# A change to a kernel

A Trainium2 kernel in raw Bass. Each change is traced through the code before it is run; then its result is given, and at the end why.

## The inputs

From the reference program:

~~~python
D_MODEL = 2048
BATCH = 1
SEQ = 256
DEPTH = 1
HEAD_DIM = 64
N_Q_HEADS = 16
N_KV_HEADS = 4
ATTN_WIDTH = N_Q_HEADS * HEAD_DIM
KV_WIDTH = N_KV_HEADS * HEAD_DIM
WINDOW = 128
BLOCK = 128
RWKV_HEAD = 64
N_RWKV_HEADS = 16
RWKV_WIDTH = N_RWKV_HEADS * RWKV_HEAD
DECAY_LORA = 64
AAA_LORA = 64
MV_LORA = 32
GATE_LORA = 160
RWKV_GN_EPS = 64e-5
ATTN_COLS = ATTN_WIDTH + 2 * KV_WIDTH
SHIFT_WIDTH = 3 * RWKV_WIDTH + DECAY_LORA + AAA_LORA + GATE_LORA
IN_WIDTH = ATTN_COLS + SHIFT_WIDTH + 2 * D_MODEL
N_GROUPS = 4
EXPERTS_PER_GROUP = 8
N_EXPERTS = N_GROUPS * EXPERTS_PER_GROUP
TOP_K = 2
EXPERT_HIDDEN = D_MODEL // 4
MOE_BLOCK = 128
NORM_EPS = 1e-5
kernel_name = "hybrid_swa_rwkv7_hmoe"
~~~

The reference program's inputs, by name, type and shape:

~~~text
x: float32 [1, 256, 2048]
attn_norm_w: float32 [1, 2048]
w_in: float32 [1, 2048, 8992]
shift_mix: float32 [1, 3360]
attn_sinks: float32 [1, 16]
rwkv_w0: float32 [1, 1024]
rwkv_w_up: float32 [1, 64, 1024]
rwkv_a0: float32 [1, 1024]
rwkv_a_up: float32 [1, 64, 1024]
rwkv_g_up: float32 [1, 160, 1024]
rwkv_k_k: float32 [1, 1024]
rwkv_k_a: float32 [1, 1024]
rwkv_r_k: float32 [1, 16, 64]
rwkv_ln_w: float32 [1, 1024]
rwkv_ln_b: float32 [1, 1024]
vres_down: float32 [0, 2048, 32]
vres_mix: float32 [0, 32]
vres_up: float32 [0, 32, 1024]
vres_v0: float32 [0, 1024]
w_branch_a: float32 [1, 1024, 2048]
w_branch_b: float32 [1, 1024, 2048]
w_out: float32 [1, 2048, 2048]
ffn_norm_w: float32 [1, 2048]
router_group_w: float32 [1, 2048, 4]
router_group_b: float32 [1, 4]
router_expert_w: float32 [1, 2048, 32]
router_expert_b: float32 [1, 32]
expert_w_gate: float32 [1, 32, 2048, 512]
expert_w_up: float32 [1, 32, 2048, 512]
expert_w_down: float32 [1, 32, 512, 2048]
final_norm_w: float32 [2048]
~~~

## The kernel

This version passes the check below. Parts that the changes do not touch are left out, as marked.

~~~python
import concourse.bass as bass
from concourse import mybir
from contextlib import ExitStack
F32 = mybir.dt.float32
F32R = mybir.dt.float32r
I32 = mybir.dt.int32
ALU = mybir.AluOpType
ACT = mybir.ActivationFunctionType
AX = mybir.AxisListType
P = 128
TOK = 256
TT = TOK // P
D = 2048
KT = D // P
# ... lines 15 to 37 left out
SLOT = 4096
RING = 4
# ... lines 40 to 84 left out
HALF_PS = ("wl", "a", "cum", "ks", "vtr", "bon", "l", "lt", "mt", "at", "bt", "mv", "kt", "ua", "rb", "g", "f", "y0", "yy", "gt", "ynt")
# ... lines 86 to 101 left out
def hybrid_layer(nc, a, out):
    with ExitStack() as ctx:
# ... lines 104 to 106 left out
        def S(name):
            if name not in sems:
                sems[name] = ctx.enter_context(nc.semaphore(name))
            return sems[name]
        ring = sb("ring", [P, RING, SLOT])
# ... lines 112 to 129 left out
        rs = sb("rs", [P, 1280])
        ps = ctx.enter_context(nc.psum_tensor("ps", [P, 8, 512], F32))
        def over(stack, name, shape, dt=F32R):
            return stack.enter_context(nc.sbuf_tensor(name, shape, dt))
        with ExitStack() as early:
            over(early, "below_w", [P, 15104], F32)
            w3 = [over(early, f"w_{x}", [P, 3, 1024]) for x in ("hi", "lo")]
            w1 = [over(early, f"w4_{x}", [P, 1, 1024]) for x in ("hi", "lo")]
# ... lines 138 to 140 left out
        with ExitStack() as late:
            m_hi, m_lo = (over(late, f"m_{x}", [P, KT, TOK]) for x in ("hi", "lo"))
            over(late, "below_n", [P, 4096], F32)
            n_hi, n_lo = (over(late, f"n_{x}", [P, KT, TOK]) for x in ("hi", "lo"))
            over(late, "below_v", [P, 25344 - 20480], F32)
            v3 = [over(late, f"v_{x}", [P, 3, 1024]) for x in ("hi", "lo")]
        arena = sb("arena", [P, 17152 + 15360])
        def C(name, n=None, at=0):
            w = dict(CONST_COLS)[name]
            return cst[:, CC[name] + at:CC[name] + at + (n or w)]
# ... lines 151 to 154 left out
        def A(at, n):
            return arena[:, at:at + n]
# ... lines 157 to 166 left out
        yT = zT[:, 16:24, :]
        def U(i, n=1):
            return A(T0 + 1024 * i, 1024 * n)
        x_sb = U(4, 4).rearrange("p (a d) -> p a d", a=TT)
        x_raw = A(ZB, 4096).rearrange("p (a d) -> p a d", a=TT)
        junk = U(0, 4).rearrange("p (a d) -> p a d", a=TT)
        probs = U(0, 2).rearrange("p (h k) -> p h k", h=8)
        probsT = U(2, 2).rearrange("p (b h q) -> p b h q", b=2, h=8)
        qT = U(4, 2).rearrange("p (c t) -> p c t", c=8)
        kTa = A(T0 + 6144, 512).rearrange("p (c t) -> p c t", c=2)
        vA = A(T0 + 6656, 512).rearrange("p (a c) -> p a c", a=TT)
        gates = [[A(8192 + 1024 * (2 * b + g), 1024).rearrange("p (a n) -> p a n", a=TT) for g in range(2)] for b in range(2)]
        hfn = A(8192, 4096).rearrange("p (a d) -> p a d", a=TT)
        fout = A(0, 4096).rearrange("p (a d) -> p a d", a=TT)
# ... lines 181 to 187 stand in the diff
        OH = A(28928, 256)
        OHW = A(29184, 256)
        CTB = A(29440, 256)
        SGT = A(29696, 128)
        HIDT = A(29824, 128)
        FW = A(30464, 2048)
        fSG, fHID, fHT = A(4096, 1024), A(5120, 1024), A(6144, 1024)
        fhT = A(0, 4096).rearrange("p (k t) -> p k t", k=KT)
        gtmp = rs[:, 0:1024].rearrange("p (b n) -> p b n", b=2)
        zs = rs[:, 0:1024].rearrange("p (b n) -> p b n", b=4)
        gate_d = nc.dram_tensor("gate_spill", [P, TT, 2 * D], F32, kind="Internal").ap()
        w_in = a["w_in"][0]
        block = ctx.enter_context(nc.Block())
        def cols(c0, half, w):
            return w_in[:, c0:c0 + w].rearrange("(k p) n -> p k n", p=P)[:, 8 * half:8 * half + 8, :]
        def slot(n, w=512):
            return ring[:, n % RING, 0:8 * w].rearrange("p (k n) -> p k n", k=8)
# ... lines 205 to 210 left out
        def late_pieces(b):
            return [v3[x][:, b, :] for x in range(2)]
        PRODUCTS = ((0, 0), (0, 1), (1, 0))
        UZ, UQ, UL, UM, UO = 48, 24, 6, 32, 32
# ... lines 215 to 218 left out
        BLOCKS = ((0, 0), (0, 1), (1, 0), (1, 1), (0, 2), (0, 3), (1, 2), (1, 3))
# ... lines 220 to 222 left out
        def q_piece(x):
            c, q = NQ + x // 4, x % 4
            if x >= UQ + UL:
                c, q = divmod(x - UQ - UL, 4)
                return NG + c, ring[:, (NG + c) % RING, 1024 * q:1024 * q + 1024], lambda o: o
            if x >= UQ:
                h, t = divmod(x - UQ, 3)
                m = (128, 128, 32)[t]
                return NL + h, slot(NL + h, LORA_W)[:, :, 128 * t:128 * t + m], \
                    lambda o: o[:, 0:8 * m].rearrange("p (k n) -> p k n", k=8)
            if x < 16:
                return c, slot(c).rearrange("p k (a j n) -> p k a j n", a=2, j=4)[:, :, :, q, :], \
                    lambda o: o.rearrange("p (k a n) -> p k a n", k=8, a=2)
            if q < 2:
# ... lines 237 to 243 stand in the diff
        def q_buffer(x):
            return x % 3, 4 + UZ + x - 2 if x >= 3 else 4 + UZ - 4 + x + 1
        NZ = 0
        NQ = NZ + 12
        NL = NQ + 6
        NG = NL + 2
        NM = NG + 16
        NO = NM + 8
        NE = NO + 8
        UPG = 3 * GE
        EW = 2 * SLOT
        SLOT_LOADS = 16 * (NO // RING + 4)
        def place(n):
            p = n % 4
            if p % 2 == (p > 1):
                return A(12288 if p else 0, EW)
            return ring[:, 2:4, :].rearrange("p s n -> p (s n)") if p == 1 else ring[:, 0:2, :].rearrange("p s n -> p (s n)")
        def second_up(i):
            return FW if i == 0 else place(4)[:, 2048 * (i - 1):2048 * i]
        assert NM % RING == 0 and NO % RING == 0
        OUT_BANK = (2, 0, 4, 6)
        def by_row(ap):
            return ap.rearrange("s (k m) -> s m k", k=4)
# ... lines 267 to 276 stand in the diff
                if per or n >= RING:
                    sp.wait_ge(S("chunk_used"), turn * per + (n - RING + 1))
                sp.dma_start(dst, src).then_inc(S(f"slot_full{n % RING}"), 16)
            xv = a["x"][0].rearrange("(a p) d -> p a d", p=P)
            sp.dma_start(cst[:, 0:256], a["consts"][:, 0:256]).then_inc(S("ident_in"), 16)
            for t in range(TT):
                sp.dma_start(x_raw[:, t, :], xv[:, t, :]).then_inc(S(f"x_in{t}"), 16)
            zc = w_in.rearrange("(k p) n -> p k n", p=P)
            for c in range(4):
                load(NZ + c, slot(NZ + c), cols(Z0 + 512 * (c // 2), c % 2, 512))
            with sp.Fori(1, 3) as i:
                for c in range(4):
                    b, h = divmod(c, 2)
                    load(NZ + c, slot(NZ + c), zc[:, 8 * h:8 * h + 8, bass.ds(i * RW + (Z0 + 512 * b), 512)], turn=i, per=4)
# ... lines 291 to 308 left out
            for c in range(8):
                sp.wait_ge(S("chunk_used"), NM + 5 + c if c < 2 else NO + c - 1)
                sp.dma_start(ring[:, c % 2, :].rearrange("p (k n) -> p k n", k=8),
                             wo[:, 8 * (c % 2):8 * (c % 2) + 8, 512 * (c // 2):512 * (c // 2) + 512])\
                    .then_inc(S(f"slot_full{c % 2}"), 16)
                if 2 <= c < 6:
                    if c == 2:
                        sp.wait_ge(S("v_used"), UM)
# ... lines 317 to 321 left out
            def uload(i, expert, last_group=False):
                w = (eg, eu, ed)[i % 3][:, bass.ds(expert, 1), :].rearrange("p e n -> p (e n)")
                if last_group and i >= UPG - 3:
                    for ev, o, n in zip((("place1", "slot_full2"), ("slot_full0", "slot_full1", "up_last"),
                                         ("place3", "down_third", "down_last"))[i - UPG + 3],
                                        (0, SLOT, SLOT + 2048), (SLOT, 2048 if i >= UPG - 2 else SLOT, 2048)):
                        sp.dma_start(place(i)[:, o:o + n], w[:, o:o + n]).then_inc(S(ev), 16)
# ... lines 329 to 333 left out
            sp.wait_ge(S("v_used"), UM + UO)
# ... lines 335 to 361 left out
            with sp.If(over > 0):
                sp.wait_ge(S("unit_used"), UPG * GROUPS)
                with sp.Fori(0, NEXP) as e:
                    sp.wait_ge(S("fb_dn_ps"), e * 2 + 1)
                    for s in range(4):
                        w = (eg if s < 2 else eu)[:, bass.ds(e, 1), SLOT * (s % 2):SLOT * (s % 2) + SLOT]
                        sp.dma_start(ring[:, s, :], w.rearrange("p e n -> p (e n)")).then_inc(S("fb_up_in"), 16)
                    sp.wait_ge(S("fb_up_used"), e + 1)
                    for s in range(2):
                        w = a["expert_w_down"][0].rearrange("e (k p) n -> p e k n", p=P)[:, bass.ds(e, 1), 2 * s:2 * s + 2, :]
                        sp.dma_start(ring[:, s, :].rearrange("p (k n) -> p k n", k=2),
# ... lines 373 to 376 left out
        def _(pool):
# ... lines 378 to 380 left out
            for dst, src in ((sink[:, :], a["attn_sinks"][0].partition_broadcast(P)), (wua[0:64, :], a["rwkv_w_up"][0]),
# ... lines 382 to 385 left out
                pool.dma_start(dst, src).then_inc(S("small_in"), 16)
# ... lines 387 to 398 left out
            for nb in range(4):
                if nb == 2:
                    pool.dma_start(x_sb[:, :, :], a["x"][0].rearrange("(a p) d -> p a d", p=P)).then_inc(S("x2_in"), 16)
# ... lines 402 to 409 left out
        def _(pe):
# ... lines 411 to 413 left out
            def tp(o, i):
                return nc.tensor.transpose(o, i, C("ident")[0:i.shape[0], 0:i.shape[0]])
            def transposes(src, ev):
                for g in range(8):
                    t, kq = divmod(g, 4)
                    for q in range(4):
                        k = 4 * kq + q
                        last = tp(ps[:, g, 128 * q:128 * q + 128], src[:, t, 128 * k:128 * k + 128])
                    last.then_inc(S(ev), 1)
            pe.wait_ge(S("ident_in"), 16)
            pe.wait_ge(S("anorm_in"), 16)
            tp(ps[:, 7, 0:16], vrow[0:16, :]).then_inc(S("pro_ps"), 1)
            for g, (t, kq) in enumerate(BLOCKS):
                if kq == 0:
# ... lines 428 to 430 left out
                for q in range(4):
                    k = 4 * kq + q
                    last = tp(ps[:, g, 128 * q:128 * q + 128], x_raw[:, t, 128 * k:128 * k + 128])
# ... lines 434 to 436 left out
            tp(ps[:, 0, 0:NVEC], vrow[0:NVEC, :]).then_inc(S("pro_ps"), 1)
# ... lines 438 to 442 left out
            def unit(buf, out, ks, start, stop):
                hi, lo = pieces(buf)
                for n, k in enumerate(ks):
                    mm(out, hi[:, 128 * n:128 * n + 128], both(k), start=start and n == 0, stop=False)
                    last = mm(out[:, 0:TOK], lo[:, 128 * n:128 * n + 128], hf(0, k), start=False, stop=stop and n == 7)
# ... lines 448 to 460 left out
            for x in range(UQ):
# ... lines 462 to 471 left out
                else:
                    for k in range(4):
                        kk = 8 * h + 4 * (c - 2) + k
                        for t in range(TT):
                            for p, (w, y) in enumerate(PRODUCTS):
# ... lines 477 to 481 left out
            for y in range(UL):
# ... lines 483 to 485 left out
                hi, lo = pieces(q_buffer(UQ + y)[0])
                for k in range(8):
                    mm(ps[0:m, 4 + t, :], hi[:, m * k:m * k + m], both(8 * h + k), start=h == 0 and k == 0, stop=False)
                    last = mm(ps[0:m, 4 + t, 0:TOK], lo[:, m * k:m * k + m], hf(0, 8 * h + k),
                              start=False, stop=h == 1 and k == 7)
                last.then_inc(S("w_used"), 1)
            for y in range(UG):
# ... lines 493 to 496 left out
                hi, lo = pieces(q_buffer(UQ + UL + y)[0])
                for t in range(TT):
                    for i in range(2):
                        for p, (w, v) in enumerate(PRODUCTS):
                            last = mm(ps[:, GD_BANK[b] + t, :], hf(v, 2 * n + i, 128 * t, 128), (hi, lo)[w][:, 512 * i:512 * i + 512],
# ... lines 502 to 526 left out
            for u in range(4):
# ... lines 528 to 540 left out
                for kb in range(n + 1):
                    for h in range(8):
                        last = tp(pt[kb][:, h, :], probs[:, h, 128 * kb:128 * kb + 128])
# ... lines 544 to 564 left out
            for hh in range(HALVES):
# ... lines 566 to 603 left out
                for ci in range(2):
                    for j in range(HJ):
                        last = tp(ps[:, 2 + ci, 128 * j:128 * j + 128], yT[:, HJ * hh + j, 128 * ci:128 * ci + 128])
# ... lines 607 to 644 left out
                for ci in range(2):
                    for j in range(HJ):
                        last = tp(ps[:, ci, 128 * j:128 * j + 128], BT[:, j, 128 * ci:128 * ci + 128])
# ... lines 648 to 654 left out
                for ci in range(2):
                    for j in range(HJ):
                        last = tp(ps[:, 4 + ci, 128 * j:128 * j + 128], KTT[:, j, 128 * ci:128 * ci + 128])
# ... lines 658 to 758 left out
                for j in range(HJ):
                    for ci in range(2):
                        last = tp(ps[:, j // 2, 256 * (j % 2) + 128 * ci:256 * (j % 2) + 128 * ci + 128],
# ... lines 762 to 766 left out
            def late_unit(left, buf, bank, ks, start, stop):
                for t in range(TT):
                    for n, k in enumerate(ks):
                        for p, (w, x) in enumerate(PRODUCTS):
                            last = mm(ps[:, bank + t, :], left[x][:, k, 128 * t:128 * t + 128],
                                      late_pieces(buf)[w][:, 512 * n:512 * n + 512],
                                      start=start and n == 0 and p == 0, stop=stop and n == 1 and p == 2)
                last.then_inc(S("v_used"), 1)
            def n_transposes(nb):
# ... lines 776 to 778 left out
                for t in range(TT):
                    for q in range(4):
                        last = tp(ps[:, 4 + 2 * (nb % 2) + t, 128 * q:128 * q + 128],
                                  gates[nb % 2][0][:, t, 128 * q:128 * q + 128])
                    last.then_inc(S("mtr_ps"), 1)
            pe.wait_ge(S("m_lo_done"), 1)
            for y in range(UM):
                c, q = divmod(y, 4)
                nb, g = divmod(c, 2)
                if y == 4:
                    pe.wait_ge(S("m_lo_done"), 3)
                if q == 0 and nb:
                    pe.wait_ge(S(("m1_done", "m2_done")[g]), nb)
                pe.wait_ge(S("v_lo"), y + 1)
# ... lines 793 to 804 stand in the diff
                    pe.wait_ge(S("rw_scaled"), 1)
# ... lines 806 to 814 stand in the diff
                nb, h = divmod(c, 2)
                if x == 0:
                    pe.wait_ge(S("m1_done"), 4)
                if x == 8:
                    pe.wait_ge(S("m2_done"), 4)
# ... lines 820 to 834 stand in the diff
            mm(ps[:, 2, 32:64], C("ones"), AM[:, 0, :], start=False, stop=True).then_inc(S("pos_ps"), 1)
            mm(ps[:, 1, 0:32], C("ones"), AM[:, 0, :], start=True, stop=False)
            mm(ps[:, 1, 0:32], C("ones"), AM[:, 1, :], start=False, stop=True).then_inc(S("count_ps"), 1)
            def gather(q):
                for k in range(4):
                    for t in range(TT):
                        last = mm(ps[:, 4 + q, 128 * k:128 * k + 128],
                                  hfn[:, t, 512 * q + 128 * k:512 * q + 128 * k + 128], OH[:, 128 * t:128 * t + 128],
                                  start=t == 0, stop=t == 1)
                last.then_inc(S("gather_ps"), 1)
            def scatter(t, banks, onto=False, quarters=range(4), stop=True):
                for nb in quarters:
                    last = mm(ps[:, banks[nb], :], CTB[32 * nb:32 * nb + 32, 128 * t:128 * t + 128], YS[32 * nb:32 * nb + 32, :],
                              start=not onto, stop=stop, tile_position=(32 * nb, 0))
                last.then_inc(S("scatter_ps"), 1)
            def carried(t, nb, bank):
                mm(ps[:, bank, :], C("ident"), x_sb[:, t, 512 * nb:512 * nb + 512], start=True, stop=False)
# ... lines 852 to 857 left out
            def experts(g, first, last_group):
# ... lines 859 to 876 left out
                for j in range(GE):
# ... lines 878 to 903 left out
                    def up_wave(i):
                        if last_expert and i != 1:
                            ev, count = (("slot_full0", SLOT_LOADS), None, ("slot_full1", SLOT_LOADS), ("up_last", 0))[i]
                            pe.wait_ge(S(ev), count + 16)
# ... lines 908 to 912 left out
                    def counts():
                        pe.wait_ge(S("ohw_done"), g * 4 + (j + 1))
                        for t in range(TT):
                            last = tp(ps[:, 3, 128 * t:128 * t + 128], OHW[:, 128 * t:128 * t + 128])
# ... lines 917 to 972 left out
            with pe.If(over > 0):
                pe.wait_ge(S("tail_add"), 3)
                for b in range(8):
                    t, kq = divmod(b, 4)
                    for k in range(4 * kq, 4 * kq + 4):
                        last = tp(ps[:, b, 128 * (k % 4):128 * (k % 4) + 128], hfn[:, t, 128 * k:128 * k + 128])
                last.then_inc(S("fb_tp"), 1)
                pe.sem_inc(S("fb_dn_ps"), 1)
                with pe.Fori(0, NEXP) as e:
# ... lines 982 to 990 left out
                    for t in range(TT):
                        for k in range(4):
                            last = tp(ps[:, 4 + t, 128 * k:128 * k + 128], fHID[:, 512 * t + 128 * k:512 * t + 128 * k + 128])
# ... lines 994 to 996 left out
                    for t in range(TT):
                        for nb in range(4):
                            for k in range(4):
                                last = mm(ps[:, 4 * t + nb, :], fHT[:, 512 * t + 128 * k:512 * t + 128 * k + 128],
                                          ring[:, k // 2, 2048 * (k % 2) + 512 * nb:2048 * (k % 2) + 512 * nb + 512],
# ... lines 1002 to 1005 left out
        def _(act):
# ... lines 1007 to 1009 left out
            def rows(name, src, at=0, n=None):
                r = VEC[name] + at
                act.dma_start(vrow[r:r + n, 0:src.shape[-1]], src).then_inc(S("anorm_in" if name == "anorm" else "vec_in"), 16)
# ... lines 1013 to 1017 left out
            rows("mix", mixw[0:1, 3 * RW + 256:3 * RW + 288], at=2, n=1)
            rows("mix", mixw[0, 0:3 * RW].rearrange("(k p) -> k p", p=P), at=3, n=24)
# ... lines 1020 to 1024 left out
            def squares(src, dst, ev):
                for t in range(TT):
                    f(dst[:, t, :], src[:, t, :], ACT.Square, accum_out=rstd[:, t:t + 1]).then_inc(S(ev), 1)
            def h_split(g):
                t, kq = BLOCKS[g]
                o = (slice(0, P), slice(4 * kq, 4 * kq + 4), slice(128 * t, 128 * t + 128))
                act.wait_ge(S("ht_done"), g + 1)
                f(h_hi[o], hT[o], ACT.Copy).then_inc(S("h_hi_done"), 1)
            for t in range(TT):
                act.wait_ge(S(f"x_in{t}"), 16)
                f(junk[:, t, :], x_raw[:, t, :], ACT.Square, accum_out=rstd[:, t:t + 1]).then_inc(S("ss_done"), 1)
# ... lines 1036 to 1040 left out
            def z_rest(e, i):
# ... lines 1042 to 1044 left out
                f(zs[:, c % 4, :], ps[:, c, TOK:2 * TOK], ACT.Copy).then_inc(S("z_rest"), 1)
            def qk_rest(c):
                act.wait_ge(S("w_used"), 4 + UZ + (8 * (c // 4) + 4 + c % 4 if c < 8 else 16 + 4 + c - 8) + 1)
                f(qT[:, c, :] if c < 8 else kTa[:, c - 8, :], ps[:, c % 8, TOK:2 * TOK], ACT.Copy).then_inc(S("z_rest"), 1)
            def z_out(e, i):
# ... lines 1050 to 1052 left out
                f(zT[:, bass.ds(i * 8 + c, 1), :].rearrange("p a t -> p (a t)"), zs[:, c % 4, :], ACT.Copy,
                  scale=omm[:, bass.ds(i * 8 + 3 + c, 1)]).then_inc(S("za_done"), 1)
            def z_hi(x, i):
                n, src = z_piece(x)
# ... lines 1057 to 1059 left out
                f(pieces(x % 4)[0].rearrange("p (k n) -> p k n", k=8), src, ACT.Copy).then_inc(S("w_hi"), 1)
# ... lines 1061 to 1076 left out
            def lora_out(t):
# ... lines 1078 to 1080 left out
                f(zs[0:m, t, :], ps[0:m, 4 + t, TOK:2 * TOK], ACT.Copy).then_inc(S("z_rest"), 1)
                act.wait_ge(S("zs_done"), 5 + 24 + t + 1)
                f(lz[0:m, t, :], zs[0:m, t, :], ACT.Copy, scale=omm[0:m, t:t + 1]).then_inc(S("za_done"), 1)
# ... lines 1084 to 1098 left out
            for x in range(UX + LAG):
                if x < UX:
                    n, src, shape = q_piece(x)
# ... lines 1102 to 1105 left out
                    f(shape(pieces(buf)[0]), src, ACT.Copy).then_inc(S("w_hi"), 1)
# ... lines 1107 to 1111 left out
                elif e == UQ - 1:
                    act.wait_ge(S("w_used"), 4 + UZ + UQ)
                    for t in range(TT):
                        f(vA[:, t, :], ps[:, 2 + t, 0:KV_W], ACT.Copy, scale=rstd[:, 4 + t:5 + t]).then_inc(S("va_done"), 1)
                elif UQ + 3 <= e < UQ + UL:
                    lora_out(e - UQ - 3)
                elif e >= UQ + UL and (e - UQ - UL) % 8 == 7:
                    if e == UQ + UL + 7:
                        act.wait_ge(S("z_done"), 4 + 27)
                    gate_out()
                    gate_out()
            act.wait_ge(S("z_done"), 4 + 27)
            f(lz[0:64, 0, :], lz[0:64, 0, :], ACT.Tanh).then_inc(S("lora_done"), 1)
            f(lz[:, 1, :], lz[:, 1, :], ACT.Sigmoid).then_inc(S("lora_done"), 1)
# ... lines 1126 to 1137 stand in the diff
                if u:
                    gate_out()
                act.wait_ge(S("sm_done"), u + 1)
                f(probs[:, :, 0:w], probs[:, :, 0:w], ACT.Exp).then_inc(S("ex_done"), 1)
                f(aes[:, :], aes[:, :], ACT.Exp).then_inc(S("ex_done"), 1)
                if u == 3:
                    gate_out()
                act.wait_ge(S("pt_ps"), u + 1)
                for kb in range(n + 1):
                    f(probsT[:, kb, :, :], ps[:, 4 - 2 * kb:6 - 2 * kb, :].rearrange("p b (h q) -> p (b h) q", h=4),
                      ACT.Copy).then_inc(S("pt_done"), 1)
                act.wait_ge(S("pv_ps"), u + 1)
                f(attnT[:, 4 * hg:4 * hg + 4, 128 * n:128 * n + 128], ps[:, 0, :].rearrange("p (c q) -> p c q", c=4),
                  ACT.Copy).then_inc(S("pv_done"), 1)
            for hh in range(HALVES):
# ... lines 1153 to 1160 left out
                f(U(7), U(6), ACT.Square).then_inc(S("sq_done"), 1)
# ... lines 1162 to 1170 left out
                def byhead(dst, banks, ev):
                    f(dst, ps[:, banks:banks + 2, :].rearrange("p b (j h x) -> p (b j) h x", j=4, h=2), ACT.Copy)\
                        .then_inc(S(ev), 1)
# ... lines 1174 to 1178 left out
                act.wait_ge(S("half_ps"), half_at("at", hh))
                f(U(4, 2).rearrange("p (g x) -> p g x", g=16)[:, :, 64:128],
                  ps[:, 4:6, :].rearrange("p b (g x) -> p (b g) x", g=8), ACT.Copy).then_inc(S("at_done"), 1)
# ... lines 1182 to 1186 left out
                f(U(4, 2).rearrange("p (g x) -> p g x", g=16)[:, :, 0:64],
                  ps[:, 2:4, :].rearrange("p b (g x) -> p (b g) x", g=8), ACT.Copy).then_inc(S("mv_done"), 1)
                for lv in range(1, 6):
                    for hp in range(2):
# ... lines 1191 to 1195 left out
                        f(U(14)[:, 512 * hp:512 * hp + 512], ps[:, hp, :], ACT.Copy).then_inc(S("v1_done"), 1)
# ... lines 1197 to 1199 left out
                f(U(12, 2).rearrange("p (b n) -> p b n", b=4), ps[:, 2:6, :], ACT.Copy, scale=-1.0)\
                    .then_inc(S("ua_done"), 1)
                act.wait_ge(S("half_ps"), half_at("y0", hh))
                f(U(8).rearrange("p (b n) -> p b n", b=2), ps[:, 0:2, :], ACT.Copy).then_inc(S("y0_done"), 1)
                act.wait_ge(S("yc_done"), hh + 1)
                f(U(4), U(5), ACT.Square).then_inc(S("ysq_done"), 1)
# ... lines 1206 to 1209 left out
                else:
                    act.wait_ge(S("chunk_used"), NG + 16)
                    f(m_hi[:, 8:16, :], attnT, ACT.Copy).then_inc(S("m_hi_done"), 1)
                    v_hi(0)
                    gate_out()
                    f(m_hi[:, 0:4, :], yT[:, 0:4, :], ACT.Copy).then_inc(S("m_hi_done"), 1)
                    v_hi(1)
                    v_hi(2)
            act.wait_ge(S("y_done"), HALVES)
            assert gate_tile[0] == 16
            f(m_hi[:, 4:8, :], yT[:, 4:8, :], ACT.Copy).then_inc(S("m_hi_done"), 1)
            def n_hi_out(nb):
                for t in range(TT):
                    o, i = n_block(nb, t)
                    act.wait_ge(S("mtr_ps"), TT * nb + t + 1)
                    f(n_hi[o], i, ACT.Copy).then_inc(S("n_hi_done"), 1)
            def x2_squares(nb, t):
# ... lines 1227 to 1233 stand in the diff
                if 8 < y < UM + 8 and y % 8 == 5:
                    n_hi_out(y // 8 - 1)
                x = y - UM
                if x > 8 and x % 8 == 3:
                    x2_squares(x // 8 - 1, 0)
# ... lines 1239 to 1247 stand in the diff
            act.wait_ge(S("lg_ps"), 1)
            for q in range(4):
                for t in range(TT):
                    f(hfn[:, t, 512 * q:512 * q + 512].rearrange("q (k p) -> q k p", k=4),
                      x_sb[:, t, :].rearrange("q (p k) -> q k p", k=KT)[:, 4 * q:4 * q + 4, :],
                      ACT.Copy, scale=rstd[:, 4 + t:5 + t]).then_inc(S("hfn_done"), 1)
            act.wait_ge(S("rt_in"), 1)
            f(rs[:, 400:408], rs[:, 400:408], ACT.Exp).then_inc(S("rt_ex"), 1)
            act.wait_ge(S("rt_in"), 2)
            f(rs[:, 408:410], rs[:, 408:410], ACT.Exp).then_inc(S("rt_ex"), 1)
            act.wait_ge(S("flag_set"), 1)
            over = act.value_load(flag[0:1, 0:1], min_val=0, max_val=1)
            def experts(g, last_group=False):
                for j in range(GE):
                    act.wait_ge(S("unit_used"), g * UPG + (3 * j + 1))
                    f(by_row(GC), ps[:, 0, :].rearrange("s (m k) -> s m k", k=4), ACT.Copy).then_inc(S("gc_done"), 1)
                    act.wait_ge(S("ct_ps"), g * 4 + (j + 1))
                    f(CTB, ps[:, 3, 0:256], ACT.Copy).then_inc(S("ct_done"), 1)
# ... lines 1266 to 1270 left out
                    f(YS, ps[:, 2, :], ACT.Copy).then_inc(S("ys_done"), 1)
# ... lines 1272 to 1276 left out
            f(A(4096, 2048), ps[:, 4:8, :].rearrange("p b n -> p (b n)"), ACT.Square, accum_out=rstd[:, 0:1]).then_inc(S("tail_sq"), 1)
            act.wait_ge(S("ms_done"), 3)
            f(rstd[:, 2:3], rstd[:, 2:3], ACT.Sqrt).then_inc(S("rt_done"), 1)
            for h in range(2):
                act.wait_ge(S("tail_add"), h + 1)
                f(A(6144 + 1024 * h, 1024), x_sb[:, 1, 1024 * h:1024 * h + 1024], ACT.Square, accum_out=sspart[:, 4 + h:5 + h])\
# ... lines 1283 to 1285 left out
            def finish():
                for n in range(8):
# ... lines 1288 to 1290 left out
                    f(junk3, x_sb[:, t, 512 * nb:512 * nb + 512], ACT.Square, accum_out=sspart[:, 4 * t + nb:4 * t + nb + 1])\
# ... lines 1292 to 1296 left out
            with act.If(over > 0):
                with act.Fori(0, NEXP) as e:
# ... lines 1299 to 1303 left out
                    f(fHT.rearrange("p (b n) -> p b n", b=2), ps[:, 4:6, :], ACT.Copy).then_inc(S("fb_ht"), 1)
# ... lines 1305 to 1307 left out
        def _(dve):
# ... lines 1309 to 1313 left out
            def inv_rms(r, squared="ss_done", count=2):
                dve.wait_ge(S(squared), count)
                if r == 1:
                    step(v.tensor_reduce(rstd[:, 0:2], sspart.rearrange("p (t n) -> p t n", t=TT), AX.X, ALU.add))
                v.tensor_scalar(rstd[:, 2:4], rstd[:, 0:2], 1.0 / D, NORM_EPS, ALU.mult, ALU.add).then_inc(S("ms_done"), 1)
                dve.wait_ge(S("rt_done"), r + 1)
                step(v.reciprocal(rstd[:, 4:6], rstd[:, 2:4]))
            def block(g):
                t, kq = BLOCKS[g]
                return slice(0, P), slice(4 * kq, 4 * kq + 4), slice(128 * t, 128 * t + 128)
# ... lines 1324 to 1327 left out
            def h_rest(g):
                dve.wait_ge(S("h_hi_done"), g + 1)
                dve.wait_ge(S("ht_done"), g + 1)
                v.tensor_tensor(h_lo[block(g)], hT[block(g)], h_hi[block(g)].bitcast(F32), ALU.subtract)\
# ... lines 1332 to 1379 left out
            def z_lo(x, i):
                n, src = z_piece(x)
                hi, lo = (o.rearrange("p (k n) -> p k n", k=8) for o in pieces(x % 4))
                dve.wait_ge(S("w_hi"), i * 16 + (x + 1))
                v.tensor_tensor(lo, src, hi.bitcast(F32), ALU.subtract).then_inc(S("w_lo"), 1)
# ... lines 1385 to 1430 left out
            for x in range(UX + LAG):
                if x < UX:
                    n, src, shape = q_piece(x)
                    hi, lo = (shape(o) for o in pieces(q_buffer(x)[0]))
                    dve.wait_ge(S("w_hi"), UZ + x + 1)
                    v.tensor_tensor(lo, src, hi.bitcast(F32), ALU.subtract).then_inc(S("w_lo"), 1)
# ... lines 1437 to 1451 left out
            for u in range(4):
# ... lines 1453 to 1460 left out
                                                  in1=sc[:, h, 0:w], op0=ALU.mult, op1=ALU.add)
                step(last)
                step(v.tensor_reduce(amax[:, :], probs[:, :, 0:w], AX.X, ALU.max))
                step(v.tensor_tensor(amax[:, :], amax[:, :], sink[:, 8 * hg:8 * hg + 8], ALU.max))
                step(v.tensor_tensor(aes[:, :], sink[:, 8 * hg:8 * hg + 8], amax[:, :], ALU.subtract))
                v.tensor_tensor(probs[:, :, 0:w], probs[:, :, 0:w], rep(amax[:, :], w), ALU.subtract)\
                    .then_inc(S("sm_done"), 1)
                dve.wait_ge(S("ex_done"), 2 * u + 2)
                step(v.tensor_reduce(asum[:, :], probs[:, :, 0:w], AX.X, ALU.add))
                step(v.tensor_tensor(asum[:, :], asum[:, :], aes[:, :], ALU.add))
                step(v.reciprocal(asum[:, :], asum[:, :]))
                v.tensor_tensor(probs[:, :, 0:w], probs[:, :, 0:w], rep(asum[:, :], w), ALU.mult)\
                    .then_inc(S("pr_done"), 1)
            dve.wait_ge(S("pv_ps"), 4)
# ... lines 1475 to 1482 stand in the diff
                dve.wait_ge(S("m_hi_done"), hi_count)
                v.tensor_tensor(m_lo[:, rows, :], src, m_hi[:, rows, :].bitcast(F32), ALU.subtract).then_inc(S("m_lo_done"), 1)
            for hh in range(HALVES):
                def ch(ap):
                    return ap.rearrange("p (j t) -> p j t", j=HJ)
                def g16(ap):
                    return ap.rearrange("p (g x) -> p g x", g=16)
                c0 = HJ * hh
                zr, zk, zv = (zT[:, 8 * w + c0:8 * w + c0 + HJ, :] for w in range(3))
                AR = U(0, 2).rearrange("p (j w t) -> p j w t", j=HJ, w=2)
                if hh:
                    dve.wait_ge(S("y_done"), hh)
                v.tensor_tensor(ch(U(6)), zk, rep(vec("k_k", c0, HJ), TOK), ALU.mult).then_inc(S("kkr_done"), 1)
# ... lines 1496 to 1543 left out
                for lv in range(1, 6):
                    for w, ev in ((0, "w_ps"), (1, "wt_ps"))[lv == 5:]:
                        for hp in range(2):
                            dve.wait_ge(S(ev), (8, 10)[w] * hh + 2 * (lv - 1) + hp + 1)
# ... lines 1548 to 1552 left out
                            v.tensor_tensor(x, x, ps[:, 2 + 2 * w + hp, :], ALU.subtract)\
# ... lines 1554 to 1588 left out
                v.tensor_tensor(g16(U(5)), g16(Y), rep(gn[:, 0, :], 64), ALU.subtract).then_inc(S("yc_done"), 1)
# ... lines 1590 to 1601 left out
                if hh == 1:
                    m_rest(slice(8, 16), attnT, 1)
                    v_lo(0)
# ... lines 1605 to 1608 left out
                if hh == 1:
                    st.on(last)
                    v_lo(1)
# ... lines 1612 to 1619 left out
            v_lo(2)
            m_rest(slice(4, 8), yT[:, 4:8, :], 3)
            m_rest(slice(0, 4), yT[:, 0:4, :], 3)
            def n_lo_out(nb):
                for t in range(TT):
                    o, i = n_block(nb, t)
                    dve.wait_ge(S("n_hi_done"), TT * nb + t + 1)
                    v.tensor_tensor(n_lo[o], i, n_hi[o].bitcast(F32), ALU.subtract).then_inc(S("n_lo_done"), 1)
            def gated(c):
                nb, g = divmod(c, 2)
                b = nb % 2
                if g == 0:
                    dve.wait_ge(S(f"gate_in{b}"), nb // 2 * 32 + 32)
                dve.wait_ge(S("v_used"), 4 * c + 4)
                v.tensor_tensor(gates[b][g], gates[b][g], ps[:, 2 - 2 * g:4 - 2 * g, :], ALU.mult)\
                    .then_inc(S(("m1_done", "m2_done")[g]), 1)
                if g:
                    dve.wait_ge(S("m1_done"), nb + 1)
# ... lines 1638 to 1647 stand in the diff
                    gated(y // 4 - 1)
                if 8 < y < UM + 8 and y % 8 == 5:
                    n_lo_out(y // 8 - 1)
                x = y - UM
                if x == 4:
                    dve.wait_ge(S("rw_in"), 32)
                    v.tensor_tensor(rw, rw, rep(vec("fnk", 0, KT), 36), ALU.mult).then_inc(S("rw_scaled"), 1)
                    dve.wait_ge(S("x2_in"), 16)
                if x > 8 and x % 8 == 2:
# ... lines 1657 to 1665 stand in the diff
                return r.rearrange("p (a n) -> p a n", a=TT)
            AM, WT, POS, WOV = R(0, 32), R(64, 32), R(128, 32), R(192, 32)
            LG, GX, EX = R(256, 36), R(400, 4), rs[:, 408:410]
            GP, GR, GOH = rs[:, 416:448].rearrange("p (a m n) -> p a m n", a=TT, m=4), R(448, 4), R(456, 4)
            TM, EL = rs[:, 464:528].rearrange("p (a e g) -> p a e g", a=TT, e=8), R(528, 8)
            EP, ER = rs[:, 544:672].rearrange("p (a m n) -> p a m n", a=TT, m=8), R(672, 8)
            O1, O2, W8 = R(688, 8), R(704, 8), R(720, 8)
            GM, GS, M1, M2, W1, W2 = (rs[:, 736 + 2 * i:738 + 2 * i] for i in range(6))
            CNT, TMP = rs[:, 748:749], R(752, 32)
            slots = C("slot")
            dve.wait_ge(S("lg_ps"), 1)
            for t in range(TT):
                last = v.scalar_tensor_tensor(out=LG[:, t, :], in0=ps[:, 2 + t, 0:36], scalar=rstd[:, 4 + t:5 + t],
                                              in1=rbias[:, :], op0=ALU.mult, op1=ALU.add)
            step(last)
            gl = LG[:, :, 0:4]
            def beaten(out, pairs_, x, n, tie):
                shape = [P, TT, n, n]
                step(v.tensor_tensor(pairs_, x.unsqueeze(2).to_broadcast(shape), x.unsqueeze(3).to_broadcast(shape), ALU.subtract))
# ... lines 1685 to 1703 left out
            v.tensor_tensor(GX, gl, rep(GM, 4), ALU.subtract).then_inc(S("rt_in"), 1)
# ... lines 1705 to 1709 left out
            v.tensor_tensor(EX, M2, M1, ALU.subtract).then_inc(S("rt_in"), 1)
# ... lines 1711 to 1713 left out
            def one_hots(where):
                for t in range(TT):
                    o = OH[:, 128 * t:128 * t + 128].rearrange("p (j s) -> p j s", j=GE)
                    last = v.tensor_tensor(o, slots.unsqueeze(1).to_broadcast([P, GE, CAP]),
                                           rep(rs[:, where(128 + 32 * t)], CAP), ALU.is_equal)
                last.then_inc(S("oh_done"), 1)
            def weighted(where):
                for t in range(TT):
                    last = v.tensor_scalar(OHW[:, 128 * t:128 * t + 128].rearrange("p (n s) -> p n s", n=4),
                                           slots.unsqueeze(1).to_broadcast([P, 4, CAP]),
                                           rs[:, where(128 + 32 * t)], rs[:, where(64 + 32 * t)], ALU.is_equal, ALU.mult)
# ... lines 1725 to 1728 left out
            def added(t, banks, ev, quarters=range(4)):
                for nb in quarters:
                    xs = x_sb[:, t, 512 * nb:512 * nb + 512]
                    last = v.tensor_tensor(xs, xs, ps[:, banks[nb], :], ALU.add)
                last.then_inc(S(ev), 1)
            one_hots(lambda at: slice(at, at + GE))
# ... lines 1735 to 1737 left out
            def picked_weights():
# ... lines 1739 to 1750 left out
                weighted(lambda at: slice(at, at + 1))
            dve.wait_ge(S("flag_set"), 1)
            over = dve.value_load(flag[0:1, 0:1], min_val=0, max_val=1)
            def experts(g, first, last_group):
# ... lines 1755 to 1759 left out
                for j in range(GE):
# ... lines 1761 to 1773 left out
                    if j == 1 and not last_group:
                        one_hots(lambda at: bass.ds(g * GE + (at + GE), GE))
# ... lines 1776 to 1779 left out
                    if not (last_group and j == GE - 1):
                        weighted(lambda at: bass.ds(g * GE + (at + j + 1), 1))
# ... lines 1782 to 1785 left out
            def last_ms(turn, t):
                dve.wait_ge(S("tail_sq"), 3 + 4 * t + 4 if turn else 1 + 2 * t)
                if turn:
                    step(v.tensor_reduce(rstd[:, t:t + 1], sspart[:, 4 * t:4 * t + 4], AX.X, ALU.add))
                elif t:
                    step(v.tensor_reduce(rstd[:, 1:2], sspart[:, 4:6], AX.X, ALU.add))
# ... lines 1792 to 1795 left out
            def last_scale(turn, t, h):
                o = slice(1024 * h, 1024 * h + 1024)
                y = x_sb[:, t, o] if turn or t else ps[:, 4 + 2 * h:6 + 2 * h, :].rearrange("p b n -> p (b n)")
# ... lines 1799 to 1814 left out
            with dve.If(over > 0):
                for nb in range(4):
                    last = v.tensor_copy(x_sb[:, 0, 512 * nb:512 * nb + 512], ps[:, 4 + nb, :])
# ... lines 1818 to 1820 left out
                for b in range(8):
                    t, kq = divmod(b, 4)
                    last = v.tensor_tensor(fhT[:, 4 * kq:4 * kq + 4, 128 * t:128 * t + 128],
                                           ps[:, b, :].rearrange("p (k t) -> p k t", k=4),
                                           rep(vec("fnorm", 4 * kq, 4), 128), ALU.mult)
                last.then_inc(S("fb_acc"), 1)
                with dve.Fori(0, NEXP) as e:
                    dve.wait_ge(S("fb_sg"), e + 1)
                    for w, src, ev in ((0, fSG, "fb_silu"), (1, fHID, "fb_hid")):
                        if w:
                            dve.wait_ge(S("fb_silu"), e + 1)
                        for t in range(TT):
                            o = slice(512 * t, 512 * t + 512)
                            last = v.tensor_tensor(fHID[:, o], src[:, o], ps[:, 2 * w + t, :], ALU.mult)
                        last.then_inc(S(ev), 1)
                    for t in range(TT):
                        dve.wait_ge(S("fb_dn_ps"), e * 2 + (t + 2))
                        xs = x_sb[:, t, :].rearrange("p (b n) -> p b n", b=4)
                        v.scalar_tensor_tensor(out=xs, in0=ps[:, 4 * t:4 * t + 4, :],
                                               scalar=rs[:, bass.ds(e + (192 + 32 * t), 1)], in1=xs,
# ... lines 1841 to 1864 left out
~~~

## The check

Each version is built for the chip and then run in the instruction-level simulator with its race detector on. The run must end, and the outputs must be finite and agree with the reference within bounds. A version can fail by a data race, a semaphore race, a deadlock, NaN or inf, wrong values, a read of memory that it has not written, or a refusal by the build. The simulator fills memory that was never written with NaN and refuses most reads of bytes that still belong to an earlier tile.

## Change 1, to the kernel above

~~~diff
--- before.py
+++ after.py
@@ -181,7 +181,7 @@
         hfT = A(8192, 4096).rearrange("p (k t) -> p k t", k=KT)
         rw = U(14)[:, 0:576].rearrange("p (k n) -> p k n", k=KT)
         junk3 = A(20480, 512)
-        sspart = rs[:, 1100:1108]
+        sspart = rs[:, 1100:1110]
         XS = A(25344, 2048).rearrange("p (k s) -> p k s", k=KT)
         YS = A(27392, 512)
         GC, UC = A(27904, 512), A(28416, 512)
@@ -237,7 +237,15 @@
                 return c, slot(c)[:, :, 128 * q:128 * q + 128], lambda o: o.rearrange("p (k n) -> p k n", k=8)
             return c, slot(c)[:, 4 * (q - 2):4 * (q - 2) + 4, KV_W:2 * KV_W], \
                 lambda o: o.rearrange("p (k n) -> p k n", k=4)
+        def last_piece(x):
+            i = x - (UM + UO - 8)
+            return i // 2 % 2, i % 2, i // 4
+        def v_view(x, ap):
+            return ap.rearrange("p (k n) -> p k n", k=4) if x >= UM + UO - 8 else ap
         def v_piece(x):
+            if x >= UM + UO - 8:
+                s, kq, h = last_piece(x)
+                return s, ring[:, s, :].rearrange("p (k n) -> p k n", k=8)[:, 4 * kq:4 * kq + 4, 256 * h:256 * h + 256]
             c = x // 4
             s = c % RING if x < UM else c % 2
             return s, ring[:, s, 1024 * (x % 4):1024 * (x % 4) + 1024]
@@ -267,10 +275,13 @@
         def n_block(nb, t):
             return (slice(0, P), slice(4 * nb, 4 * nb + 4), slice(128 * t, 128 * t + 128)), \
                 ps[:, 4 + 2 * (nb % 2) + t, :].rearrange("p (k t) -> p k t", k=4)
+        X2 = ((0, 512, 0), (512, 512, 0), (1024, 512, 0), (1536, 256, 0), (1792, 256, 256))
+        FT_BANK = (2, 0, 4, 0, 0)
         def hft_out(eng, copy, how, nb, t, ev):
+            at, w, o = X2[nb]
             eng.wait_ge(S("ft_ps"), 2 * nb + t + 1)
-            copy(hfT[:, 4 * nb:4 * nb + 4, 128 * t:128 * t + 128], ps[:, OUT_BANK[nb] + t, :].rearrange("p (k t) -> p k t", k=4),
-                 *how).then_inc(S(ev), 1)
+            copy(hfT[:, at // 128:(at + w) // 128, 128 * t:128 * t + 128],
+                 ps[:, FT_BANK[nb] + t, o:o + w].rearrange("p (k t) -> p k t", k=w // 128), *how).then_inc(S(ev), 1)
         @block.sync
         def _(sp):
             def load(n, dst, src, turn=0, per=0):
@@ -793,12 +804,23 @@
                 late_unit((m_hi, m_lo), y % 3, 2 - 2 * g, range(8 - 8 * g + 2 * q, 8 - 8 * g + 2 * q + 2), q == 0, q == 3)
                 if y > 8 and y % 8 == 2:
                     n_transposes(y // 8 - 1)
+            def last_unit(x):
+                s, kq, h = last_piece(UM + x)
+                for t in range(TT):
+                    for n in range(4):
+                        for p, (w, y) in enumerate(PRODUCTS):
+                            last = mm(ps[:, OUT_BANK[3] + t, 256 * h:256 * h + 256],
+                                      (n_hi, n_lo)[y][:, 8 * s + 4 * kq + n, 128 * t:128 * t + 128],
+                                      late_pieces((UM + x) % 3)[w][:, 256 * n:256 * n + 256],
+                                      start=s + kq == 0 and n == 0 and p == 0, stop=s + kq == 2 and n == 3 and p == 2)
+                last.then_inc(S("v_used"), 1)
             def hf_transposes(nb):
+                at, w, o = X2[nb]
                 for t in range(TT):
                     pe.wait_ge(S("x2_done"), 2 * nb + t + 1)
-                    for q in range(4):
-                        last = tp(ps[:, OUT_BANK[nb] + t, 128 * q:128 * q + 128],
-                                  x_sb[:, t, 512 * nb + 128 * q:512 * nb + 128 * q + 128])
+                    for q in range(w // 128):
+                        last = tp(ps[:, FT_BANK[nb] + t, o + 128 * q:o + 128 * q + 128],
+                                  x_sb[:, t, at + 128 * q:at + 128 * q + 128])
                     last.then_inc(S("ft_ps"), 1)
             def logits(nb):
                 if nb == 0:
@@ -806,9 +828,9 @@
                 pe.wait_ge(S("hft_act"), nb + 1)
                 pe.wait_ge(S("hft_dve"), nb + 1)
                 for t in range(TT):
-                    for k in range(4 * nb, 4 * nb + 4):
+                    for k in range(X2[nb][0] // 128, sum(X2[nb][0:2]) // 128):
                         last = mm(ps[:, 2 + t, 0:36], hfT[:, k, 128 * t:128 * t + 128], rw[:, k, :], start=k == 0, stop=k == KT - 1)
-                if nb == 3:
+                if nb == 4:
                     last.then_inc(S("lg_ps"), 1)
             for x in range(UO):
                 c, q = divmod(x, 4)
@@ -820,15 +842,22 @@
                 if x < 8 and x % 2 == 0:
                     pe.wait_ge(S("n_lo_done"), TT * (x // 2 + 1))
                 pe.wait_ge(S("v_lo"), UM + x + 1)
-                late_unit((n_hi, n_lo), (UM + x) % 3, OUT_BANK[nb], range(8 * h + 2 * q, 8 * h + 2 * q + 2), h == 0 and q == 0, h == 1 and q == 3)
+                if nb < 3:
+                    late_unit((n_hi, n_lo), (UM + x) % 3, OUT_BANK[nb], range(8 * h + 2 * q, 8 * h + 2 * q + 2), h == 0 and q == 0, h == 1 and q == 3)
+                else:
+                    last_unit(x)
                 if x == 2:
                     n_transposes(3)
                 if x > 8 and x % 8 == 2:
                     hf_transposes(x // 8 - 1)
                 if x > 8 and x % 8 == 5:
                     logits(x // 8 - 1)
-            hf_transposes(3)
-            logits(3)
+                if x == UO - 3:
+                    hf_transposes(3)
+                if x == UO - 2:
+                    logits(3)
+            hf_transposes(4)
+            logits(4)
             pe.wait_ge(S("picks"), 1)
             AM = rs[:, 0:64].rearrange("p (a e) -> p a e", a=TT)
             mm(ps[:, 2, 0:64], C("upper"), rs[:, 0:64], start=True, stop=False)
@@ -1126,12 +1155,12 @@
             f(lz[0:32, 2, :], lz[0:32, 2, :], ACT.Sigmoid).then_inc(S("lora_done"), 1)
             def v_hi(y):
                 s, src = v_piece(y)
-                if y % 4 == 0:
-                    c = y // 4
+                if y % 4 == 0 and y < UM + UO - 4 or y == UM + UO - 6:
+                    c = 15 if y == UM + UO - 6 else y // 4
                     act.wait_ge(S(f"slot_full{s}"), 16 * (NM // RING + (c // RING + 1 if y < UM else 3 + (c - 8) // 2)))
                 if y >= 3:
                     act.wait_ge(S("v_used"), y - 2)
-                f(late_pieces(y % 3)[0], src, ACT.Copy).then_inc(S("v_hi"), 1)
+                f(v_view(y, late_pieces(y % 3)[0]), src, ACT.Copy).then_inc(S("v_hi"), 1)
             for u in range(4):
                 n, hg = divmod(u, 2)
                 w = 128 * (n + 1)
@@ -1227,7 +1256,8 @@
                 act.wait_ge(S("x2_done"), 2 * nb + t + 1)
                 if nb or t:
                     act.wait_ge(S("sp_done"), TT * nb + t)
-                f(junk3, x_sb[:, t, 512 * nb:512 * nb + 512], ACT.Square, accum_out=sspart[:, 4 * t + nb:4 * t + nb + 1])\
+                at, w, o = X2[nb]
+                f(junk3[:, 0:w], x_sb[:, t, at:at + w], ACT.Square, accum_out=sspart[:, 5 * t + nb:5 * t + nb + 1])\
                     .then_inc(S("sp_done"), 1)
             for y in range(3, UM + UO):
                 v_hi(y)
@@ -1239,9 +1269,12 @@
                     x2_squares(x // 8 - 1, 1)
                 if x > 8 and x % 8 == 6:
                     hft_out(act, f, [ACT.Copy], x // 8 - 1, 0, "hft_act")
+            hft_out(act, f, [ACT.Copy], 3, 0, "hft_act")
             x2_squares(3, 0)
-            hft_out(act, f, [ACT.Copy], 3, 0, "hft_act")
             x2_squares(3, 1)
+            x2_squares(4, 0)
+            hft_out(act, f, [ACT.Copy], 4, 0, "hft_act")
+            x2_squares(4, 1)
             act.wait_ge(S("ms_done"), 2)
             f(rstd[:, 2:4], rstd[:, 2:4], ACT.Sqrt).then_inc(S("rt_done"), 1)
             act.wait_ge(S("rstd_done"), 1)
@@ -1475,8 +1508,8 @@
             def v_lo(y):
                 hi, lo = late_pieces(y % 3)
                 dve.wait_ge(S("v_hi"), y + 1)
-                v.tensor_tensor(lo, v_piece(y)[1], hi.bitcast(F32), ALU.subtract).then_inc(S("v_lo"), 1)
-                if y % 4 == 3:
+                v.tensor_tensor(v_view(y, lo), v_piece(y)[1], v_view(y, hi).bitcast(F32), ALU.subtract).then_inc(S("v_lo"), 1)
+                if y % 4 == 3 and y < UM + UO - 8 or y in (UM + UO - 3, UM + UO - 1):
                     dve.wait_ge(S("v_lo"), y + 1)
                     dve.sem_inc(S("chunk_used"), 1)
             def m_rest(rows, src, hi_count):
@@ -1638,10 +1671,11 @@
                     dve.wait_ge(S("m2_done"), nb + 1)
                     v.tensor_tensor(gates[b][0], gates[b][0], gates[b][1], ALU.add).then_inc(S("mg_done"), 1)
             def x2(nb):
-                dve.wait_ge(S("v_used"), UM + 8 * nb + 8)
+                at, w, o = X2[nb]
+                dve.wait_ge(S("v_used"), UM + (at + w) // 64)
                 for t in range(TT):
-                    xs = x_sb[:, t, 512 * nb:512 * nb + 512]
-                    v.tensor_tensor(xs, xs, ps[:, OUT_BANK[nb] + t, :], ALU.add).then_inc(S("x2_done"), 1)
+                    xs = x_sb[:, t, at:at + w]
+                    v.tensor_tensor(xs, xs, ps[:, OUT_BANK[min(nb, 3)] + t, o:o + w], ALU.add).then_inc(S("x2_done"), 1)
             for y in range(3, UM + UO):
                 v_lo(y)
                 if y >= 6 and y <= UM + 2 and y % 4 == 2:
@@ -1657,9 +1691,12 @@
                     x2(x // 8 - 1)
                 if x > 8 and x % 8 == 6:
                     hft_out(dve, v.tensor_copy, [], x // 8 - 1, 1, "hft_dve")
-            x2(3)
+                if x == UO - 2:
+                    x2(3)
             hft_out(dve, v.tensor_copy, [], 3, 1, "hft_dve")
-            inv_rms(1, "sp_done", 8)
+            x2(4)
+            hft_out(dve, v.tensor_copy, [], 4, 1, "hft_dve")
+            inv_rms(1, "sp_done", 10)
             dve.sem_inc(S("rstd_done"), 1)
             def R(at, n, w=None):
                 r = rs[:, at:at + TT * n]
~~~

### Trace

1. Hunks in order.
   - `sspart` widens to `rs[:, 1100:1110]`.
   - `last_piece`, `v_view` and `v_piece` give the last eight weight units a [P,4,256] view of ring slots 0 and 1.
   - `X2`, `FT_BANK` and `hft_out` cut the fourth column block into two of 256, with transposes in banks 0 and 1.
   - `last_unit` writes banks 6 and 7 in column halves.
   - `hf_transposes` and `logits` get five turns, and the fourth moves into the loop at x=29 and x=30.
   - `v_hi` changes its `slot_full` waits. `x2_squares` uses 5t+nb. The ACT tail is extended.
   - `v_lo` moves the `chunk_used` increments. `x2` gets new counts. The DVE loop runs `x2(3)` at x=30, then `x2(4)`, and `inv_rms` waits for 10.

2. Pieces. UM=32 and UO=32, so the last eight are y=56..63 with i=y-56. The (s,kq,h) values are (0,0,0), (0,1,0), (1,0,0), (1,1,0), (0,0,1), (0,1,1), (1,0,1), (1,1,1). The ring slot is loaded as `(k n)` with k=8 and n=512, so `[:, 4*kq:4*kq+4, 256*h:256*h+256]` is 4x256=1024 elements, the size of a late piece. `last_unit` pairs piece row n with left index `8*s+4*kq+n`. That covers 0..15 once for each h, and the values are right.

3. Slot waits. y=56 waits `slot_full0` with c=14: 3+6//2=6. y=58 is the first piece with s=1, and it waits `slot_full1` with c=15: 3+7//2=6. y=60 and y=62 reread slots that are already full. Could a slot be released early? `chunk_used` rises at y=61, the last reader of slot 0, and at y=63, the last reader of slot 1. The total stays at two for chunks 14 and 15. `v_lo(y)` follows `v_hi(y)` by `wait_ge(S("v_hi"), y + 1)`, so ACT has read as well. This closes.

4. Accumulation flags. `start` is true at i=0 and again at i=4, in the same bank 6+t. Does the second start destroy the first half? The Trainium skill's PSUM page says `first_mm` clears bits over the bank and leaves data alone. Half 0 received its last matmul at i=3, so nothing adds to it later. Its values stay, and half 1 accumulates from i=4 through i=7. This closes.

5. Counts of `x2`. (at+w)/64 gives 8, 16, 24, 28, 32. Half 0 is complete when x=24..27 are done, at `v_used` = 60. Half 1 is complete at 64. `x2_done` ends at 10, and `ft_ps`, `hft_act` and `hft_dve` end at 10, 5 and 5.

6. Deadlock at the tail.
   - PE runs unit 29, then `logits(2)` waiting for `hft_act` and `hft_dve` >= 3. ACT and DVE supply them at x=30.
   - DVE needs `v_lo(62)`, hence `v_hi(62)`, which waits for `v_used` >= 60, already reached by unit 27.
   - DVE then runs `x2(3)`, and PE passes `hf_transposes(3)` on `x2_done` 7 and 8.
   - PE runs unit 30, whose piece is ready, then `logits(3)` waits for `hft_act` 4 and `hft_dve` 4. ACT gets there after `v_hi(63)` (`v_used` >= 61, from unit 28) and DVE after `v_lo(63)`.
   - Unit 31 follows, then `x2(4)` at 64, transposes 4, both copies and `logits(4)`. No cycle appears.

7. PSUM use by the moved transposes. `FT_BANK[3]` and `FT_BANK[4]` are banks 0 and 1, at columns 0 and 256. Earlier use of these banks was block 1, whose copies finished before `logits(1)` at x=21 or later on PE. Transposes 4 write columns 256:512 while copies 3 might read 0:256 of the same bank. PE passed `logits(3)` first, which waits for both copies. This closes by the `hft_act` and `hft_dve` waits at nb+1=4.

8. Banks 6 and 7. `x2(3)` reads `ps[:, OUT_BANK[min(nb, 3)] + t, o:o + w]`, that is banks 6 and 7, columns 0:256, on DVE. From x=28 onward PE writes `ps[:, OUT_BANK[3] + t, 256:512]`, again banks 6 and 7. Is the read ordered against units 28 and 29?
   - The wait in `x2(3)` is `v_used` >= 32+28=60, which only unit 27 must satisfy.
   - DVE arrives after `v_lo(62)`. That needs `v_hi(62)`, whose wait is `act.wait_ge(S("v_used"), y - 2)` = 60, unit 27 again.
   - `hft_out(2,1)`, just before it on DVE, waits for `ft_ps` 6, incremented after unit 26 on PE.
   - In the other direction, unit 28 waits for `v_lo` 61 and unit 29 for `v_lo` 62. Neither needs `x2(3)`. PE first meets `x2_done` 7 in `hf_transposes(3)`, which stands after unit 29.
   So units 28 and 29 are unordered with `x2(3)`. Only units 30 and 31 are held behind it.

9. Does the column split protect the access? The Trainium skill's PSUM page states that a TensorE write and a VectorE read in one bank and quadrant at the same time collide even at disjoint columns. Both accesses span all 128 partitions, so all quadrants coincide.
   The overlap is also plausible in time. After unit 27, ACT copies 1024 elements, DVE subtracts 1024 and copies one 512 block, and then `x2(3)` begins. Units 28 and 29 hold 48 matmuls of 256 columns, several microseconds of PE work. Before the change, `x2(3)` ran after `v_used` 64, with no further matmul into banks 6 and 7 in that phase.

10. `x2(4)` reads banks 6 and 7 after count 64, when every unit is finished. This is ordered.

11. Statistics. `x2_squares` writes 5t+nb, so columns 0..9 all get a write, and `inv_rms` reduces `(t n)` with n=5 after `sp_done` 10. ACT increments that ten times: six in the loop and four after. The width `junk3[:, 0:w]` matches. Whether columns 1108 and 1109 carry another name stands in lines left out. The printed users of `rs` stop below 1100.

12. Weighing. Values, counts and slot releases close. The one open fault is step 8: the DVE read of banks 6 and 7 in `x2(3)` has nothing ordering it against the PE writes of units 28 and 29 to the same banks. The byte ranges are disjoint, so the failure depends on the bank rule being enforced by bank, as step 9 describes. The forecast is a PSUM bank conflict between `x2(3)` and `last_unit(28)` or `last_unit(29)`.

Verdict before the run: it fails with a data race (chance of passing: 27 in 100).

### Result

The version failed with a data race.

~~~text
PsumBankConflict: PSUM bank conflict (core 0): DVE READ(ps) and the earlier PE WRITE(ps) both use PSUM bank 6, partitions 0-31, and nothing orders them: the earlier instruction is PE instruction #4641 and engine DVE is only synchronized with PE instructions through #4612.
Prior Instruction I-4939 :  PE Matmult out=[dt.float32@ps_set+3328:[[4096, 128], [1, 256]]] in=[dt.float32r@v_hi_set+1280:[[3072, 128], [1, 256]], dt.float32r@n_lo_set+1280:[[4096, 128], [1, 128]]] start_tensor_calc=False stop_tensor_calc=False tile_size=(128, 128) tile_position=(0, 0) 
Current Instruction I-8794 : DVE TensorTensor wait:S[v_used]>=60 out=[dt.float32@arena_set+22784:[[32512, 128], [1, 256]]] in=[dt.float32@arena_set+22784:[[32512, 128], [1, 256]], dt.float32@ps_set+3072:[[4096, 128], [1, 256]]] op=AluOpType.add  update:S[x2_done]++1
~~~

## Trying a fix

Step 8 found it: `x2(3)`, waiting for `v_used` 60, reads bank 6 from +3072, unordered with PE #4641, unit 29's write at +3328. Writing the second half into idle banks 0 and 1 avoids holding PE; both small transposes must then move to banks 4 and 5.

~~~diff
--- before.py
+++ after.py
@@ -277,5 +277,6 @@
                 ps[:, 4 + 2 * (nb % 2) + t, :].rearrange("p (k t) -> p k t", k=4)
         X2 = ((0, 512, 0), (512, 512, 0), (1024, 512, 0), (1536, 256, 0), (1792, 256, 256))
-        FT_BANK = (2, 0, 4, 0, 0)
+        X2_BANK = OUT_BANK + (0,)
+        FT_BANK = (2, 0, 4, 4, 4)
         def hft_out(eng, copy, how, nb, t, ev):
             at, w, o = X2[nb]
@@ -810,5 +811,5 @@
                     for n in range(4):
                         for p, (w, y) in enumerate(PRODUCTS):
-                            last = mm(ps[:, OUT_BANK[3] + t, 256 * h:256 * h + 256],
+                            last = mm(ps[:, X2_BANK[3 + h] + t, 256 * h:256 * h + 256],
                                       (n_hi, n_lo)[y][:, 8 * s + 4 * kq + n, 128 * t:128 * t + 128],
                                       late_pieces((UM + x) % 3)[w][:, 256 * n:256 * n + 256],
@@ -1676,5 +1677,5 @@
                 for t in range(TT):
                     xs = x_sb[:, t, at:at + w]
-                    v.tensor_tensor(xs, xs, ps[:, OUT_BANK[min(nb, 3)] + t, o:o + w], ALU.add).then_inc(S("x2_done"), 1)
+                    v.tensor_tensor(xs, xs, ps[:, X2_BANK[nb] + t, o:o + w], ALU.add).then_inc(S("x2_done"), 1)
             for y in range(3, UM + UO):
                 v_lo(y)
~~~

Units 28 to 31 now write banks 0 and 1, which `logits(1)` found free through `hft_act` and `hft_dve` 2, while `x2(3)` reads banks 6 and 7. Transposes 3 enter banks 4 and 5 after `logits(2)`, transposes 4 after `logits(3)`, so all copies are finished. No count changes. The remaining risk is left-out code: another user of `rs` columns 1108 and 1109, or ring loads relying on the old release points. Chance of passing: 85 in 100.

The patched version passed the check.

The pass confirms that no unordered bank sharing is left around `x2(3)`; the patched version was not run on a chip. It cures the fault by placement: no wait or count is added, `x2(3)` still runs beside units 28 and 29, and the five-turn split stays. The three edits were run only together. By the printed lines the try's "both small transposes must then move" is too strong. Transposes 3 must leave banks 0 and 1, because their start would clear the bank's bits while the second half is still being accumulated there, so that unit 30 would overwrite instead of add; unit 30 would also write there with nothing ordering it against the copies in `hft_out` of turn 3. Transposes 4 could have stayed: they follow unit 31 on PE, and their waits on `x2_done` 9 and 10 put each write behind the read of that bank in `x2(4)`. The printed lines show no second place to mend.

## Why change 1 failed

The deciding rule is in the Trainium skill's PSUM page: TensorE and VectorE may not use one bank and quadrant together, even at disjoint columns. Before the change `x2(3)` waited for the last unit, and `hf_transposes(3)` waited for each read before writing that bank. On a chip, accesses that overlap in time would raise a collision error and mostly give wrong reads.

The trace in hindsight. Step 8 decided it, and step 9 supplied the bank rule for disjoint columns; its 48 matmuls recount as two units of 2\*4\*3. The last sentence of step 9 is too broad: before the change `hf_transposes(3)` also wrote `OUT_BANK[3] + t`, banks 6 and 7, after `x2(3)`, but its waits on `x2_done` 7 and 8 ordered each write behind the read of that bank. The message settles the doubt in step 12 about whether the rule is enforced by bank. The doubt in step 11, columns 1108 and 1109 of `rs`, rested on left-out lines; the patched version keeps that slice, so the check finds no fault there. Its pass also supports steps 3, 5 and 6 on slot releases, counts and deadlock, as far as the simulator goes. It does not test step 4, because the two halves now lie in different banks, so the second `start` no longer falls in the first half's bank; step 4 rests on the PSUM page.

To carry over. When one engine uses PSUM while another may still be using it, as when one column half of an output block is read while the next is accumulated, check that the two accesses lie in different banks or different quadrants, or that they are ordered; disjoint columns are not enough.
